# A change to a kernel

A Trainium2 kernel in Tile. Each change is traced through the code before it is run; then its result is given, and at the end why.

## The inputs

From the reference program:

~~~python
D_MODEL = 1024
BATCH = 1
SEQ = 1024
DEPTH = 1
N_MEM = 256
D_MIX = D_MODEL
D_A = D_MIX // 4
D_B = D_MIX // 4
D_C = D_MIX // 2
H_A = 4
H_B = 4
H_C = 4
DH_A = D_A // H_A
DH_B = D_B // H_B
DH_C = D_C // H_C
CHUNK = 128
CONV_B = 31
CONV_C = 4
CONV_F = 3
N_XHEADS = 4
DH_X = D_MODEL // N_XHEADS
D_FF = ((8 * D_MODEL // 3 + 255) // 256) * 256
D_IN = 2 * D_A + 2 * D_B + 2 * D_C + 2 * H_C
RMS_EPS = 1e-6
LN_EPS = 1e-5
kernel_name = "hybrid_gmlp_conformer_mlstm_trunk"
_drawn_inputs = setup_inputs
def setup_inputs(seed: int = 0) -> dict:
    key = jax.random.key(seed)
    ks = iter(jax.random.split(key, 48))
    def nrm(shape, scale):
        return jax.random.normal(next(ks), shape, jnp.float32) * scale
    L = DEPTH
    return {
        "x": nrm((BATCH, SEQ, D_MODEL), 1.0),
        "mem": nrm((BATCH, N_MEM, D_MODEL), 1.0),
        "norm_mix_g": 1.0 + nrm((L, D_MODEL), 0.02),
        "w_in": nrm((L, D_MODEL, D_IN), D_MODEL ** -0.5),
        "b_igate": nrm((L, H_C), 0.1),
        "b_fgate": jax.random.uniform(next(ks), (L, H_C), jnp.float32, 3.0, 6.0),
        "ln_a_g": 1.0 + nrm((L, D_A), 0.02),
        "ln_a_b": nrm((L, D_A), 0.02),
        "w_s": nrm((L, H_A, CHUNK, CHUNK), CHUNK ** -0.5),
        "b_s": 1.0 + nrm((L, H_A, CHUNK), 0.1),
        "conv_b_w": nrm((L, CONV_B, D_B), CONV_B ** -0.5),
        "conv_b_b": nrm((L, D_B), 0.02),
        "gn_b_g": 1.0 + nrm((L, D_B), 0.02),
        "gn_b_b": nrm((L, D_B), 0.02),
        "conv_c_w": nrm((L, CONV_C, D_C), CONV_C ** -0.5),
        "conv_c_b": nrm((L, D_C), 0.02),
        "w_q_c": nrm((L, H_C, DH_C, DH_C), DH_C ** -0.5),
        "w_k_c": nrm((L, H_C, DH_C, DH_C), DH_C ** -0.5),
        "w_v_c": nrm((L, H_C, DH_C, DH_C), DH_C ** -0.5),
        "hn_c_g": 1.0 + nrm((L, D_C), 0.02),
        "skip_c": 1.0 + nrm((L, D_C), 0.02),
        "w_out": nrm((L, D_MIX, D_MODEL), D_MIX ** -0.5),
        "norm_x_g": 1.0 + nrm((L, D_MODEL), 0.02),
        "norm_mem_g": 1.0 + nrm((L, D_MODEL), 0.02),
        "w_xq": nrm((L, D_MODEL, D_MODEL), D_MODEL ** -0.5),
        "w_xkv": nrm((L, D_MODEL, 2 * D_MODEL), D_MODEL ** -0.5),
        "w_xo": nrm((L, D_MODEL, D_MODEL), D_MODEL ** -0.5),
        "norm_ffn_g": 1.0 + nrm((L, D_MODEL), 0.02),
        "w_up": nrm((L, D_MODEL, 2 * D_FF), D_MODEL ** -0.5),
        "conv_f_w": nrm((L, CONV_F, D_FF), CONV_F ** -0.5),
        "conv_f_b": nrm((L, D_FF), 0.02),
        "w_down": nrm((L, D_FF, D_MODEL), D_FF ** -0.5),
        "final_g": 1.0 + nrm((D_MODEL,), 0.02),
    }
def setup_inputs(seed=0):
    import zlib
    import numpy as np
    out = dict(_drawn_inputs(seed))
    spreads = {}
    factors = {'norm_mix_g': 2.946,
     'b_igate': 192.335,
     'ln_a_g': 8.0,
     'ln_a_b': 8.0,
     'conv_b_b': 5.063,
     'gn_b_g': 8.0,
     'gn_b_b': 8.0,
     'conv_c_b': 4.638,
     'hn_c_g': 8.0,
     'skip_c': 8.0,
     'norm_x_g': 8.0,
     'norm_mem_g': 8.0,
     'norm_ffn_g': 13.346,
     'conv_f_b': 16.62,
     'final_g': 20.624}
    for name, (base, spread) in spreads.items():
        noise = np.random.default_rng([zlib.crc32(name.encode()), seed]).standard_normal(out[name].shape)
        drawn = base * np.exp(spread * noise) if base else spread * noise
        out[name] = __import__('jax').numpy.asarray(drawn.astype(out[name].dtype))
    for name, factor in factors.items():
        out[name] = (out[name] * factor).astype(out[name].dtype)
    return out
~~~

## The kernel

This version passes the check below. Parts that the changes do not touch are left out, as marked.

~~~python
from contextlib import ExitStack
import concourse.bass as bass
from concourse import mybir
from concourse.masks import make_identity
F32 = mybir.dt.float32
F32R = mybir.dt.float32r
AF = mybir.ActivationFunctionType
ALU = mybir.AluOpType
AX = mybir.AxisListType
PSUM = bass.MemoryType.PSUM
P = 128
D = 1024
KT = D // P
S = 1024
TN = 512
WARM = 11
TB = 512
NB = S // TB
NM = 256
NCH = S // P
HC = 4
NXH = 4
FF = 2816
NFF = FF // P
NCK = 2
NST = 8 * NCK
EPS_RMS = 1e-6
EPS_LN = 1e-5
LATER = 400
T4, T2 = 6, 4
YA, YB, YH = 4, 2, 4
SEQ = [("v",), ("gates",), ("conv", 0), ("conv", 1), ("head", 0), ("head", 1), ("out", 0), ("norm", 0),
       ("head", 2), ("u", 0), ("out", 1), ("out", 2), ("u", 1), ("norm", 1), ("head", 3), ("out", 3)]
TILES = dict(conv=lambda j: [4 + j, 6 + j], v=lambda: [2, 3], head=lambda j: [8 + j], out=lambda j: [12 + j],
             u=lambda j: [j])
XLOAD = [2, 3, 5, 7, 8, 9, 10, 11]
C_MIX, C_X, C_MEM, C_FFN, C_FIN = 0, 8, 16, 24, 32
C_CBW = 40
C_GNG = C_CBW + 62
C_GNB = C_GNG + 2
C_CCW = C_GNB + 2
C_CCB = C_CCW + 16
C_HNG = C_CCB + 4
C_SKIP = C_HNG + 4
C_CBB = C_SKIP + 4
C_CFW = C_CBB + 2
C_CFB = C_CFW + 3 * NFF
C_GATE = C_CFB + NFF
C_LNG = C_GATE + 8
C_LNB = C_LNG + 2
C_BS = C_LNB + 2
C_BM = C_BS + 256
C_SG = C_BM + 8
C_SN = C_SG + 2
C_ALL = C_SN + 4
HALF0, HALF1 = C_CBW, C_CBB
class Stream:
    def __init__(self, nc, pool, srcs, ahead):
        self.nc, self.pool, self.srcs, self.ahead = nc, pool, srcs, ahead
        self.made, self.at = [], 0
        self.raws, self.nraw = pool, 2
    def _issue(self, between=()):
        i = len(self.made)
        nc = self.nc
        src = self.srcs[i]
        raw = self.raws.tile([P, 1056], F32, tag="raw", name=f"raw{i}", bufs=self.nraw)
        if self.small(src):
            both = self.side.tile([P, 2, 512], F32R, tag="side", name=f"w{i}", bufs=2)
            hi, lo = both[:, 0], both[:, 1]
        else:
            hi = self.pool.tile([P, 1088], F32R, tag="whi", name=f"whi{i}")
            lo = self.pool.tile([P, 1088], F32R, tag="wlo", name=f"wlo{i}")
# ... lines 73 to 78 left out
        for j, (s, part) in enumerate(parts):
# ... lines 80 to 90 left out
    def small(src):
        return len(src.shape) == 3
    def fill(self):
        while len(self.made) < len(self.srcs):
            if sum(not self.small(src) for src in self.srcs[self.at:len(self.made)]) > self.ahead:
                break
            self._issue()
    def next(self):
        self.fill()
        self.at += 1
        return self.made[self.at - 1]
def trunk(ctx, tc, a, outT, outN):
    nc = tc.nc
    mm = nc.tensor.matmul
    V, A, G = nc.vector, nc.scalar, nc.gpsimd
    const = ctx.enter_context(tc.tile_pool(name="const", bufs=1))
    const.tile([P, 24], F32, name="pad")
    big = ctx.enter_context(tc.tile_pool(name="big", bufs=6))
    wstack = ExitStack()
    wst = wstack.enter_context(tc.tile_pool(name="wst", bufs=3))
    mixc = ExitStack()
    mconst = mixc.enter_context(tc.tile_pool(name="mconst", bufs=1))
    pacc = ctx.enter_context(tc.tile_pool(name="pacc", bufs=4, space=PSUM))
    pms = ctx.enter_context(tc.tile_pool(name="pms", bufs=4, space=PSUM))
    dram = ctx.enter_context(tc.tile_pool(name="dram", bufs=1, space=bass.MemoryType.DRAM))
    def acc_ps(name):
        return pacc.tile([P, TB], F32, tag="acc", name=name)
    def ms_ps(name):
        return pms.tile([P, TB], F32, tag="ms", name=name)
    start = ExitStack()
    sp = start.enter_context(tc.tile_pool(name="start", bufs=1))
    cst = const.tile([P, C_ALL], F32, name="cst")
    nc.sync.dma_start(out=cst[:, 0:C_CBW], in_=a["cst"][:, 0:C_CBW])
    memT = sp.tile([P, KT, NM], F32, name="memT")
    msrc = a["memT"].rearrange("(k p) m -> p k m", p=P)
    nc.sync.dma_start(out=memT[:, 0:2], in_=msrc[:, 0:2])
    wsT = mconst.tile([P, 4, P], F32, name="wsT")
    def col(c):
        return cst[:, c:c + 1]
    kvd = dram.tile([16, P, NM], F32, name="kvd")
# ... lines 131 to 140 left out
    def splitg(hi, lo, src, g):
        A.activation(out=hi, in_=src, func=AF.Identity, scale=g)
        V.scalar_tensor_tensor(out=lo, in0=src, scalar=g, in1=hi.bitcast(F32), op0=ALU.mult, op1=ALU.subtract)
    def split(hi, lo, src):
        A.copy(out=hi, in_=src)
        V.tensor_tensor(out=lo, in0=src, in1=hi.bitcast(F32), op=ALU.subtract)
    mhl = (sp.tile([P, KT, NM], F32R, name="mhi"), sp.tile([P, KT, NM], F32R, name="mlo"))
    def split_mem(ks):
        for k in ks:
            splitg(mhl[0][:, k], mhl[1][:, k], memT[:, k], col(C_MEM + k))
    def load_mem(k):
        nc.sync.dma_start(out=memT[:, k:k + 2], in_=msrc[:, k:k + 2])
    st.raws, st.nraw = sp, 4
    ones = const.tile([P, P], F32, name="ones")
    V.memset(ones, 1.0)
    ps = ms_ps("warm")
    for i in range(WARM):
        mm(ps[:, 0:P], lhsT=ones, rhs=ones, start=True, stop=True)
    scr = sp.tile([P, 1], F32, name="scr")
    A.activation(out=scr, in_=ones[:, 0:1], func=AF.Identity)
    split_mem(range(0, 2))
    st._issue([lambda: (load_mem(2), split_mem([2, 3])), lambda: (load_mem(4), split_mem([4, 5]))])
# ... lines 163 to 166 left out
    ident = const.tile([P, P], F32, name="ident")
    make_identity(nc, ident)
    onesr = const.tile([P, P], F32R, name="onesr")
    V.tensor_copy(out=onesr, in_=ones)
    mhalf = const.tile([P, 32], F32, name="mhalf")
    V.memset(mhalf, -0.5)
    def mm3(ps, w, x, ws, xs, first, last):
        mm(ps, lhsT=ws(w[0]), rhs=xs(x[0]), start=first, stop=False)
        mm(ps, lhsT=ws(w[0]), rhs=xs(x[1]), start=False, stop=False)
        mm(ps, lhsT=ws(w[1]), rhs=xs(x[0]), start=False, stop=last)
    def gemm(ps, w, x, ks=range(KT)):
        ks = list(ks)
        for i, k in enumerate(ks):
            mm3(ps, w, x, lambda t: t[:, k * P:(k + 1) * P], lambda t: t[:, k, :], i == 0, i == len(ks) - 1)
    def rstd(dst, src, mul, eps, n, pool, t=None):
        t = pool.tile([P, 32], F32, tag="rstd", name="rstd", bufs=2) if t is None else t
        V.tensor_scalar(out=t[:, :n], in0=src, scalar1=mul, scalar2=eps, op0=ALU.mult, op1=ALU.add)
        G.tensor_tensor(out=dst, in0=t[:, :n], in1=mhalf[:, :n], op=ALU.pow)
    def sumsq(acc, src, first, pool, eng=G):
        if first:
            A.activation(out=acc, in_=src, func=AF.Square)
        else:
            n = acc.shape[-1]
            sq = pool.tile([P, TB], F32, tag="sq", name="sq", bufs=2)
            A.activation(out=sq[:, :n], in_=src, func=AF.Square)
            eng.tensor_tensor(out=acc, in0=acc, in1=sq[:, :n], op=ALU.add)
    def rms_tok(rs, accs, nt, pool, spare=None):
        ps = ms_ps("ssq")
        for t in range(nt):
            for i, acc in enumerate(accs):
                mm(ps[:, t:t + 1], lhsT=acc[:, t * P:(t + 1) * P], rhs=ones[:, 0:1], start=i == 0,
                   stop=i == len(accs) - 1)
        rstd(rs, ps[:, 0:nt], 1.0 / D, EPS_RMS, nt, pool, spare)
    def rms_bc(dst, rs, nt, pool, tag="sq", dpool=None):
        ps = ms_ps("rsb")
        dg = (dpool or pool).tile([P, 4, P], F32, tag=tag, name="dg", bufs=dict(sq=2, t=3, t2=T2, u=4)[tag])
        V.tensor_tensor(out=dg[:, 0:nt], in0=ident[:, None, :].to_broadcast([P, nt, P]),
                        in1=rs[:, 0:nt, None].to_broadcast([P, nt, P]), op=ALU.mult)
        mm(ps[:, :nt * P], lhsT=ones, rhs=dg[:, 0:nt, :].rearrange("p t c -> p (t c)"), start=True, stop=True)
        if dst is None:
            return ps[:, :nt * P]
        A.copy(out=dst, in_=ps[:, :nt * P])
    x = [big.tile([P, KT, TB], F32, tag="b16", name=f"x{b}") for b in range(NB)]
    xsrc = a["xT"].rearrange("(k p) t -> p k t", p=P)
    sqm = sp.tile([P, NM], F32, name="sqm")
    for k in range(KT):
        sumsq(sqm, memT[:, k], k == 0, sp)
    rsm = sp.tile([P, 2], F32, name="rsm")
    rsmb = sp.tile([P, NM], F32, name="rsmb")
    rs1 = const.tile([P, NCH], F32, name="rs1")
    rsb = const.tile([P, NB, TB], F32, name="rsb")
    hn = [(big.tile([P, KT, TB], F32R, tag="b16", name=f"h1hi{b}"),
           big.tile([P, KT, TB], F32R, tag="b16", name=f"h1lo{b}")) for b in range(NB)]
    sqx = [sp.tile([P, TB], F32, name=f"sqx{b}") for b in range(NB)]
    wait = []
    for n in range(16):
        w = st.next()
        if n in XLOAD:
# ... lines 225 to 230 left out
        if n < 8:
            ps = acc_ps("kv")
            gemm(ps[:, :NM], w, mhl)
            def put(n=n, ps=ps):
                kv = rsb[:, n // 2 % 2, n % 2 * NM:(n % 2 + 1) * NM]
                V.tensor_tensor(out=kv, in0=ps[:, :NM], in1=rsmb, op=ALU.mult)
                nc.scalar.dma_start(out=kvd[4 * (n // 2) + n % 2], in_=kv)
            wait.append(put)
        else:
            if n == 8:
                pv = [ms_ps("pv0"), ms_ps("pv1"), acc_ps("pv2"), acc_ps("pv3")]
            k = n - 8
            for i, ps in enumerate(pv):
                m, f = i // 2, i % 2
                mm3(ps, mhl, w, lambda t: t[:, k, m * P:(m + 1) * P], lambda t: t[:, f * TB:(f + 1) * TB],
                    k == 0, k == KT - 1)
        if n == 1:
            rms_tok(rsm, [sqm], 2, sp)
        if n == 2:
            rms_bc(rsmb, rsm, 2, sp)
        if n > 1:
            for f in wait:
                f()
            wait = []
        if n == 12:
            st.raws, st.nraw = wst, 2
        if n - 2 in XLOAD:
            k = XLOAD.index(n - 2)
            for b in range(NB):
                splitg(hn[b][0][:, k], hn[b][1][:, k], x[b][:, k], col(C_MIX + k))
                sumsq(sqx[b], x[b][:, k], k == 0, sp)
    for i, ps in enumerate(pv):
        m, f = i // 2, i % 2
        vs = rsb[:, f] if m == 0 else sp.tile([P, TB], F32, tag="sq", name="vs", bufs=2)
        A.activation(out=vs, in_=ps, func=AF.Identity, scale=rsm[:, m:m + 1])
        for j in range(2):
            nc.scalar.dma_start(out=kvd[4 * (2 * f + j) + 2 + m], in_=vs[:, j * NM:(j + 1) * NM])
    for b in range(NB):
        rms_tok(rs1[:, 4 * b:4 * b + 4], [sqx[b]], 4, sp)
    blk64 = mconst.tile([P, P], F32, name="blk64")
    V.memset(blk64, 0.0)
    V.memset(blk64[0:64, 0:64], 1.0 / 64)
    V.memset(blk64[64:128, 64:128], 1.0 / 64)
    bm = cst[0:32, C_BM:C_BM + 8]
    selg = mconst.tile([16, P], F32R, name="selg")
    for g in range(2):
        V.tensor_scalar(out=selg[:, 64 * g:64 * g + 64], in0=ones[0:16, 0:64], scalar1=cst[0:16, C_SG + g:C_SG + g + 1],
                        scalar2=None, op0=ALU.mult)
    seln = mconst.tile([64, 4, P], F32R, name="seln")
    for h in range(4):
        V.tensor_scalar(out=seln[:, h], in0=ones[0:64, :], scalar1=cst[0:64, C_SN + h:C_SN + h + 1], scalar2=None,
                        op0=ALU.mult)
    V.tensor_scalar(out=cst[:, HALF0:HALF1], in0=cst[:, HALF0:HALF1], scalar1=0.5, scalar2=None, op0=ALU.mult)
    start.close()
    mix = ExitStack()
    mp = mix.enter_context(tc.tile_pool(name="mix", bufs=2, reuse_waits="tile"))
    def t4(name, bufs=None):
        return mp.tile([P, 1040], F32, tag="t4", name=name, bufs=T4)
    def t2(name):
        return mp.tile([P, TB], F32, tag="t2", name=name, bufs=T2)
# ... lines 291 to 293 left out
    y = [big.tile([P, KT, TB], F32, tag="b16", name=f"y{b}") for b in range(NB)]
    def small(name, n, p=P, bufs=1):
        return mp.tile([p, n], F32, name=name, bufs=bufs)
    emt, atok, wg, dec = small("emt", 32), small("atok", 32), small("wg", 32), small("dec", 32)
    mb = small("mb", 64)
    Mb = mp.tile([64, NCH, P], F32R, name="Mb", bufs=1)
    def blockrows(dst, src):
        n = src.shape[0]
        V.tensor_tensor(out=dst, in0=src[:, None, :].to_broadcast([n, NCH, P]),
                        in1=bm[0:n, :, None].to_broadcast([n, NCH, P]), op=ALU.mult)
    gif = small("gif", 64)
    def gating():
        itok, ftok = gif[:, 0:32], gif[:, 32:64]
        lab, lmn, lf = small("lab", 32), small("lmn", 32), small("lf", 32)
        A.activation(out=lab, in_=ftok, func=AF.Abs)
        A.activation(out=lab, in_=lab, func=AF.Exp, scale=-1.0)
        A.activation(out=lab, in_=lab, func=AF.Ln, bias=ones[:, 0:1])
        V.tensor_scalar(out=lmn, in0=ftok, scalar1=0.0, scalar2=None, op0=ALU.min)
        V.tensor_tensor(out=lf, in0=lmn, in1=lab, op=ALU.subtract)
        yield
        ps = ms_ps("grow")
# ... lines 315 to 317 left out
        A.copy(out=grow, in_=ps[0:32, 0:256])
        gx = t2("gx")
        bc, ar, cm, Mr = (gx[0:32, i * P:(i + 1) * P] for i in range(4))
        V.tensor_tensor_scan(out=bc, data0=ones[0:32, :], data1=grow[:, P:], initial=0.0, op0=ALU.mult, op1=ALU.add)
        V.tensor_tensor(out=ar, in0=grow[:, 0:P], in1=bc, op=ALU.subtract)
        V.tensor_tensor_scan(out=cm, data0=ar, data1=ar, initial=-3.0e38, op0=ALU.max, op1=ALU.max)
        yield
        ps = ms_ps("r1")
# ... lines 326 to 328 left out
        A.copy(out=r1, in_=ps[0:1, 0:64])
# ... lines 330 to 339 left out
        ps = ms_ps("mb")
        mm(ps[:, 0:64], lhsT=ones[0:1, :], rhs=r2, start=True, stop=True)
        A.copy(out=mb, in_=ps[:, 0:64])
        ps = ms_ps("mc")
        mm(ps[0:32, 0:1], lhsT=r2[:, 0:32], rhs=ones[0:1, 0:1], start=True, stop=True)
        mcol = small("mcol", 1, 32)
        A.copy(out=mcol, in_=ps[0:32, 0:1])
# ... lines 347 to 349 left out
        ps = ms_ps("tk")
        nc.tensor.transpose(ps[:, 0:32], bc, ident[0:32, 0:32])
        nc.tensor.transpose(ps[:, 32:64], ar, ident[0:32, 0:32])
        A.activation(out=emt, in_=ps[:, 0:32], func=AF.Exp, scale=-1.0)
        A.copy(out=atok, in_=ps[:, 32:64])
        V.tensor_tensor(out=wg, in0=atok, in1=mb[:, 32:64], op=ALU.subtract)
        A.activation(out=wg, in_=wg, func=AF.Exp)
        V.tensor_tensor(out=dec, in0=mb[:, 0:32], in1=mb[:, 32:64], op=ALU.subtract)
        A.activation(out=dec, in_=dec, func=AF.Exp)
        Mh = mp.tile([32, P], F32R, tag="mhgh", name="Mh", bufs=1)
# ... lines 360 to 364 left out
    def flush():
        todo, deferred[:] = deferred[:], []
        for f in todo:
            f()
    def staged(gen):
        def step():
            try:
                next(gen)
            except StopIteration:
                return
            deferred.append(step)
        step()
    def ztile(evac):
        w = st.next()
        for b in range(NB):
            ps = acc_ps("z")
            gemm(ps, w, hn[b])
            evac(b, ps)
            flush()
    def scaled(dst, b, ps):
        V.tensor_tensor(out=dst, in0=ps, in1=rsb[:, b], op=ALU.mult)
    def silu2(dst, u, th):
        V.scalar_tensor_tensor(out=dst, in0=th, scalar=1.0, in1=u, op0=ALU.add, op1=ALU.mult)
    def head(j):
        r0 = 8 * j
        wqkv = mp.tile([P, 3, P], F32, tag="wqkv", name="wqkv", bufs=2)
# ... lines 391 to 393 left out
        def qk():
            ps = ms_ps("qk")
            mm(ps[:, 0:P], lhsT=wqkv[:, 0], rhs=wqkv[:, 1], start=True, stop=True)
            A.activation(out=wqkv[:, 0], in_=ps[:, 0:P], func=AF.Copy, scale=float(P) ** -0.5)
# ... lines 398 to 431 left out
        def oc_evac(b, ps):
            bs = slice(b * TB, (b + 1) * TB)
            scaled(oc[:, bs], b, ps)
            A.activation(out=oc[:, bs], in_=oc[:, bs], func=AF.Tanh, scale=0.5)
# ... lines 436 to 464 left out
        st6 = mp.tile([P, NCH, 6], F32, tag="st6", name="st6")
        mv = mp.tile([P, NCH, 2], F32, tag="mv", name="mv")
        C = None
        for g0, g1 in ((0, 3), (3, 6), (6, 8)):
# ... lines 469 to 475 left out
            for c in range(g0, g1):
# ... lines 477 to 479 left out
                if c < NCH - 1:
                    Cn = mp.tile([P, 129], F32, tag="C", name="C", bufs=3)
# ... lines 482 to 486 left out
                    C = Cn
# ... lines 488 to 492 left out
    def head_out(j, oc, oc_evac, num3, mv):
        r0 = 8 * j
        ztile(oc_evac)
        dm = mp.tile([P, NCH], F32, tag="dm", name="dm")
# ... lines 497 to 500 left out
        vr = mp.tile([P, NCH], F32, tag="vr", name="vr")
        V.tensor_tensor(out=vr, in0=mv[:, :, 1], in1=dm, op=ALU.mult)
        V.tensor_tensor(out=vr, in0=vr, in1=dm, op=ALU.mult)
        rr = mp.tile([P, NCH], F32, tag="rr", name="rr")
        rstd(rr, vr, 1.0, EPS_LN, NCH, mp)
        V.tensor_tensor(out=rr, in0=rr, in1=dm, op=ALU.mult)
        mr = mp.tile([P, NCH], F32, tag="mr", name="mr")
# ... lines 508 to 511 left out
        def finish_head():
            for _ in range(YH):
                yield
            for b in range(NB):
                ps = ms_ps("hT")
                for c in range(4):
                    nc.tensor.transpose(ps[:, c * P:(c + 1) * P], num3[:, 4 * b + c, 0:P], ident)
                yj = y[b][:, 4 + j]
                A.activation(out=yj, in_=yj, func=AF.Copy, scale=col(C_SKIP + j))
                V.scalar_tensor_tensor(out=yj, in0=ps, scalar=col(C_HNG + j), in1=yj, op0=ALU.mult, op1=ALU.add)
                V.scalar_tensor_tensor(out=yj, in0=oc[:, b * TB:(b + 1) * TB], scalar=1.0, in1=yj,
                                       op0=ALU.add, op1=ALU.mult)
        staged(finish_head())
    gv = mp.tile([P, 2, NCH], F32, name="gv", bufs=1)
    gr = small("gr", 16)
    grT = small("grT", P, 16)
    geo = mp.tile([P, 2, 16], F32, name="geo", bufs=1)
# ... lines 529 to 532 left out
    def cb(name):
        return mp.tile([P, 1056], F32, tag="cb", name=name, bufs=4)
    def pairs(v):
        return v.rearrange("p (m e) -> p m e", e=2)
    def conv_b(j):
        at = cb("a")
        yp = cb("yp")
        X = [yp[:, 0:528], yp[:, 528:1056]]
# ... lines 541 to 543 left out
        def g_evac(b, ps):
            th = t2("gth")
            scaled(th, b, ps)
            A.activation(out=th, in_=th, func=AF.Tanh, scale=0.5)
            silu2(yp.rearrange("p (e m) -> p m e", e=2)[:, 15 + b * 256:15 + (b + 1) * 256],
                  pairs(at[:, b * TB:(b + 1) * TB]), pairs(th))
# ... lines 550 to 554 left out
        u = [pairs(y[b][:, 2 + j]) for b in range(NB)]
        def taps(dst, src, ws, first=None):
            for i, wk in enumerate(ws):
                if i == 0 and first is None:
                    V.tensor_scalar(out=dst, in0=src[:, 0:TB], scalar1=wk, scalar2=None, op0=ALU.mult)
                else:
                    V.scalar_tensor_tensor(out=dst, in0=src[:, i:i + TB], scalar=wk, in1=dst, op0=ALU.mult,
                                           op1=ALU.subtract if i == 0 else ALU.add)
        with tc.high_priority(offset=-LATER):
# ... lines 564 to 576 left out
    def conv_b_out(j):
        def mean(b):
            u = y[b][:, 2 + j]
            ps = ms_ps("gnm")
            mm(ps, lhsT=blk64, rhs=u, start=True, stop=True)
            V.tensor_tensor(out=u, in0=u, in1=ps, op=ALU.subtract)
            sq = mp.tile([P, TB], F32, tag="tb", name="gsq", bufs=1)
            A.activation(out=sq, in_=u, func=AF.Square)
            return sq
        def var(b, sq):
            ps = ms_ps("gnv")
            for c in range(4):
                mm(ps[:, 2 * c:2 * c + 2], lhsT=sq[:, c * P:(c + 1) * P], rhs=blk64[:, 0:P:64], start=True, stop=True)
            V.tensor_copy(out=gv[:, :, 4 * b:4 * b + 4], in_=ps[:, 0:8].rearrange("p (c g) -> p g c", g=2))
        def finish_b():
# ... lines 592 to 601 left out
            gh = mp.tile([32, P], F32R, tag="mhgh", name="gh", bufs=1)[0:16]
# ... lines 603 to 605 left out
            for src in (gh.bitcast(F32), grT):
                g = mp.tile([P, 1040], F32R, tag="t4", name="Gb", bufs=T4)[0:16, 0:S]
# ... lines 608 to 611 left out
            for b in range(NB):
# ... lines 613 to 618 left out
                th = mp.tile([P, TB], F32, tag="tb", name="bth", bufs=1)
# ... lines 620 to 623 left out
    def gmlp():
        vt = [t4("vt0"), t4("vt1")]
        vt4 = [v[:, 0:1024].rearrange("p (c d) -> p c d", c=4) for v in vt]
        st6 = mp.tile([P, NCH, 6], F32, tag="st6", name="st6")
        mv = mp.tile([P, NCH, 2], F32, tag="mv", name="mv")
        wv2 = [st.next() for _ in range(2)]
        def bcast():
            yield
            for b in range(NB):
                rms_bc(rsb[:, b], rs1[:, 4 * b:4 * b + 4], 4, mp, "t2")
                yield
# ... lines 635 to 651 left out
        rv = mp.tile([P, NCH], F32, tag="rr", name="rv")
# ... lines 653 to 656 left out
        bs2 = mp.tile([P, 2, P], F32, name="bs2", bufs=1)
        ps = ms_ps("ws")
# ... lines 659 to 664 left out
        def spatial(b):
            for j in range(2):
                ps = ms_ps("sT")
                for c in range(4):
                    for i in range(2):
                        h = 2 * j + i
                        mm(ps[64 * i:64 * i + 64, c * P:(c + 1) * P], lhsT=vt4[b][:, c, 64 * h:64 * h + 64],
                           rhs=wsT[:, h], start=True, stop=True)
                V.scalar_tensor_tensor(out=y[b][:, j].rearrange("p (c t) -> p c t", c=4),
                                       in0=ps.rearrange("p (c t) -> p c t", c=4),
                                       scalar=col(C_LNG + j), in1=bs2[:, None, j].to_broadcast([P, 4, P]),
                                       op0=ALU.mult, op1=ALU.add)
        def finish_a():
            for _ in range(YA):
                yield
            for b in range(NB):
                spatial(b)
                yield
        staged(finish_a())
    def gmlp_out(j, b, ps):
        t = t2("gl")
        scaled(t, b, ps)
        A.activation(out=t, in_=t, func=AF.Gelu)
        V.tensor_tensor(out=y[b][:, j], in0=t, in1=y[b][:, j], op=ALU.mult)
    made = {}
    def make_head(j):
        made[j] = head(j)
# ... lines 692 to 700 left out
    ap = att.enter_context(tc.tile_pool(name="att", bufs=2, reuse_waits="tile"))
    st.side = ap
    def new_hl(name, b):
        return (big.tile([P, KT, TB], F32R, tag="b16", name=f"{name}hi{b}"),
                big.tile([P, KT, TB], F32R, tag="b16", name=f"{name}lo{b}"))
    def resid(b, n, ps, s=slice(0, TB)):
        V.tensor_tensor(out=h[b][:, n, s], in0=h[b][:, n, s], in1=ps, op=ALU.add)
    korder = [6, 1, 0, 2, 4, 5, 7, 3]
    rs2 = const.tile([P, NCH], F32, name="rs2")
    rsn = const.tile([P, NCH], F32, name="rsn")
    yhl, h, h2 = [], [], []
    def split_y(b, i):
        k = korder[i]
        split(yhl[b][0][:, k], yhl[b][1][:, k], y[b][:, k])
    def split_h(b, n):
        splitg(h2[b][0][:, n], h2[b][1][:, n], h[b][:, n], col(C_X + n))
    def q_part(b, d, wq, q):
        ps = acc_ps("q")
        gemm(ps, wq[d], h2[b])
        t = ap.tile([P, 2, TB], F32R, tag="q", name="q", bufs=6)
        split(t[:, 0], t[:, 1], ps)
        q[b].append((t[:, 0], t[:, 1]))
# ... lines 723 to 725 left out
    def load_h(b, n):
        nc.sync.dma_start(out=h[b][:, n], in_=xsrc[:, n, b * TB:(b + 1) * TB])
    h.append(big.tile([P, KT, TB], F32, tag="b16", name="h0"))
    yhl.append(new_hl("y", 1))
    def scales2(b, sqa):
        bs = slice(4 * b, 4 * b + 4)
        rms_tok(rs2[:, bs], [sqa], 4, ap)
        V.tensor_scalar(out=rsn[:, bs], in0=rs2[:, bs], scalar1=-1.0 / 16, scalar2=None, op0=ALU.mult)
        V.tensor_scalar(out=rs2[:, bs], in0=rs2[:, bs], scalar1=1.0 / 16, scalar2=None, op0=ALU.mult)
    sq2 = [rsb[:, b] for b in range(NB)]
    for b in range(NB):
# ... lines 737 to 753 left out
        if b == 0:
            h.append(big.tile([P, KT, TB], F32, tag="b16", name="h1"))
    for n in range(KT):
        split_h(1, n)
    ORDER = ["P1", "P6", "P5", "P7", "P2", "P4", "P3"]
    pending = []
    def catch_up():
        todo, pending[:] = pending[:], []
        for f in todo:
            f()
    def scores(b, q, kT):
        pT = (ap.tile([P, 2, TB], F32R, tag="phi", name="phi"), ap.tile([P, 2, TB], F32R, tag="plo", name="plo"))
        pt = []
        for t2 in range(2):
# ... lines 768 to 776 left out
            mx = ap.tile([P, 2], F32, tag="mx", name="mx")
            V.tensor_reduce(out=mx, in_=ps3, axis=AX.X, op=ALU.max)
            V.tensor_tensor(out=mx, in0=mx, in1=rsn[:, 4 * b + 2 * t2:4 * b + 2 * t2 + 2], op=ALU.mult)
            pr = ap.tile([P, 2, NM], F32, tag="pr", name="pr")
            sm = ap.tile([P, 2], F32, tag="sm", name="sm")
# ... lines 782 to 788 left out
            def turn(t2=t2, pr=pr):
                if t2 == 0:
                    pt.extend([ms_ps("pt0"), ms_ps("pt1")])
                for i in range(2):
                    for m in range(2):
                        t = 2 * t2 + i
                        nc.tensor.transpose(pt[m][:, t * P:(t + 1) * P], pr[:, i, m * P:(m + 1) * P], ident)
                if t2 == 1:
                    for m in range(2):
                        split(pT[0][:, m], pT[1][:, m], pt[m])
            pending.append(turn)
        return pT
    def att_out(b, Bt, pT, last=None, hook=None):
        for n in range(KT):
            if n == 4:
                catch_up()
            if n == 2 and hook is not None:
                hook()
            ps = acc_ps("ao")
            for m in range(2):
                mm3(ps, Bt, pT[m], lambda t: t[:, m, n * P:(n + 1) * P], lambda t: t, m == 0, m == 1)
            resid(b, n, ps)
            if last is not None:
                last(n)
    NSH = NXH - 1
    od = {p: dram.tile([P, NSH, TB], F32, name=f"od{p}") for p in ORDER}
    o3d = dram.tile([P, 2, TB], F32, name="o3d")
    def o_tile(name, n=4):
        return ap.tile([P, TB], F32, tag=f"o{n}", name=name, bufs=n)
    def o_part(hd, b, v, pT, o):
        for d in range(2):
# ... lines 820 to 822 left out
            if hd == NSH and b == 0:
                t = ap.tile([P, 2, TB], F32R, tag="q", name="o3", bufs=6)
# ... lines 825 to 834 left out
        def put(p, t):
            (nc.sync if hd == NSH - 1 else nc.gpsimd).dma_start(out=od[p][:, hd], in_=t)
# ... lines 837 to 859 left out
    for n in range(NSH - 1):
# ... lines 861 to 864 left out
        for b in range(NB):
            q_part(0, b, w, nq)
            pT.append(scores(b, q[b], kT))
        for b in range(NB):
            q_part(1, b, w, nq)
# ... lines 870 to 876 left out
    for b in range(NB):
        q_part(0, b, w, nq)
        pT.append(scores(b, q[b], kT))
    o_part(NSH - 1, 0, v, pT[0], o)
    kT = st.next()
# ... lines 882 to 884 left out
    w3 = big.tile([P, 2, 2, D], F32R, tag="b16", name="w3")
    for d in range(2):
        raw = wst.tile([P, 1056], F32, tag="raw", name="w3r", bufs=2)
# ... lines 888 to 893 left out
    o_part(NSH, 0, v, p3[0], o)
    p3.append(scores(1, nq[1], kT))
    att_out(0, (w3[:, 0], w3[:, 1]), [(o[d, 0][:, 0], o[d, 0][:, 1]) for d in range(2)])
    os_at = tc.cur_priority
    o_part(NSH, 1, v, p3[1], o)
    hd = [[dram.tile([P, TB], F32, name=f"hd{b}{n}") for n in range(KT)] for b in range(NB)]
    sq3 = [[rsb[:, b]] for b in range(NB)]
    rs3 = const.tile([P, NCH], F32, name="rs3")
    def scales3(b, pool, tag):
        bs = slice(4 * b, 4 * b + 4)
        rms_tok(rs3[:, bs], sq3[b], 4, pool)
        pending.append(lambda: rms_bc(rsb[:, b], rs3[:, bs], 4, pool, tag))
    def keep(b, new_tile, lone):
        done = []
        def last(n):
            nc.sync.dma_start(out=hd[b][n], in_=h[b][:, n])
            sq = new_tile() if done else sq3[b][0]
            A.activation(out=sq, in_=h[b][:, n], func=AF.Square)
            if len(done) >= KT - lone:
                sq3[b].append(sq)
            elif done:
                G.tensor_tensor(out=sq3[b][0], in0=sq3[b][0], in1=sq, op=ALU.add)
            done.append(n)
        return last
    att.close()
    wstack.close()
    fo = ExitStack()
    fp = {tag: fo.enter_context(tc.tile_pool(name=f"f{tag}", bufs=2, reuse_waits="tile"))
          for tag in ("w2", "s", "raw", "u")}
    fp["w1"] = fp["u"]
    fx = {p: fo.enter_context(tc.tile_pool(name=f"fx{p}", bufs=1, reuse_waits="tile")) for p in ("P4", "P3", "P2")}
    rs4 = const.tile([P, 4], F32, name="rs4")
    HB = TB
    W2 = dict(P1=("A", 0), P2=("A", 1), P6=("S", 0), P5=("S", 1), P7=("R", 0), P3=("R", 1), P4=("Z", 0))
    BANK = dict(P1="X", P2="X", P6="Y", P7="Y", P4="Y", P5="Z", P3="Z")
    def op_tile(name, extra=False):
        t = (opx if extra else big).tile([P, 2, 4, HB], F32R, tag="x16" if extra else "b16", name=name)
        return t[:, 0], t[:, 1]
    def fill_op(op, src, k0=0, k1=4):
        A.copy(out=op[0][:, k0:k1], in_=src)
        V.tensor_tensor(out=op[1][:, k0:k1], in0=src, in1=op[0][:, k0:k1].bitcast(F32), op=ALU.subtract)
    class Unit:
        def __init__(self, pool, name, load, take, nk=4, nraw=3):
            self.pool, self.name, self.load, self.take = pool, name, load, take
            self.width, self.nraw = nk * P, nraw
            self.w, self.ps, self.u3 = {}, {}, None
        def tile(self, tag, bufs, n, dt=F32):
            return self.pool[tag].tile([P, n, self.width] if dt == F32 else [P, 2, n, self.width], dt, tag=tag,
                                  name=f"{tag}{self.name}", bufs=bufs)
        def fetch(self):
            self.raw = [self.tile("raw", self.nraw, 2) for i in range(2)]
            for i in range(2):
                self.load(i, self.raw[i])
        def part(self, key, src, n, t=None):
            t = t or self.tile(f"w{n}", 4 if n == 2 else 1, n, F32R)
            A.copy(out=t[:, 0], in_=src)
            V.tensor_tensor(out=t[:, 1], in0=src, in1=t[:, 0].bitcast(F32), op=ALU.subtract)
            self.w[key] = t
        def prep_a(self):
            self.part("A", self.raw[0], 2)
        def prep_s(self):
            r, v = self.raw
            s = self.tile("s", 1 if self.nraw == 2 else 2, 2)
            V.tensor_tensor(out=s[:, 1], in0=v[:, 0], in1=v[:, 1], op=ALU.add)
            V.tensor_tensor(out=s[:, 0], in0=s[:, 1], in1=r[:, 0], op=ALU.subtract)
            self.part("S", s, 2)
            self.s = s
        def prep_r(self):
            r, v = self.raw
            s = r if self.nraw == 2 else self.tile("s", 2, 2)
            V.tensor_tensor(out=s[:, 0], in0=r[:, 0], in1=v[:, 0], op=ALU.subtract)
            V.tensor_tensor(out=s[:, 1], in0=r[:, 1], in1=self.s[:, 0], op=ALU.subtract)
            self.part("R", s, 2)
        def prep_z(self):
            self.part("Z", self.raw[1][:, 1:2], 1)
        def prod(self, p, op):
            bank = BANK[p]
            first = p in ("P1", "P6", "P5")
            if first:
                self.ps[bank] = ms_ps(f"{bank}{self.name}") if bank == "Z" else acc_ps(f"{bank}{self.name}")
            ps = self.ps[bank]
            key, i = W2[p]
            w = self.w[key][:, :, i]
            n = op[0].shape[1]
            for k in range(n):
                for j, (wi, xi) in enumerate(((0, 0), (0, 1), (1, 0))):
                    mm(ps, lhsT=w[:, wi, k * P:(k + 1) * P], rhs=op[xi][:, k], start=first and k == 0 and j == 0,
                       stop=k == n - 1 and j == 2, skip_group_check=True)
            self.take(self, p)
    UB = [6]
    def u_tile(name):
        return fp["u"].tile([P, HB], F32, tag="u", name=name, bufs=UB[0])
    def sums(u, p, c11, c12, c21, c22):
        ps = u.ps[BANK[p]]
# ... lines 988 to 1003 left out
    def part_in(hi, lo, src):
        nc.sync.dma_start(out=lo.bitcast(F32), in_=src)
        def part():
            A.copy(out=hi, in_=lo.bitcast(F32))
            V.tensor_tensor(out=lo, in0=lo.bitcast(F32), in1=hi.bitcast(F32), op=ALU.subtract)
        return part
    loaded = []
    def behind(n):
        while len(loaded) > n:
            loaded.pop(0)()
    def run(u, nxt, ops, hooks={}, order=ORDER):
# ... lines 1015 to 1029 left out
        def load(i, raw):
            nc.sync.dma_start(out=raw.rearrange("p a b -> p (a b)"), in_=a["w_ox"][j + 4 * i])
        def add(b, n, x):
            V.tensor_tensor(out=h[b][:, n], in0=h[b][:, n], in1=x, op=ALU.add)
# ... lines 1034 to 1061 left out
    keep0 = keep(0, lambda: u_tile("sq"), 2)
    ounits = [ox_unit(j) for j in range(4)]
    with tc.high_priority(offset=tc.cur_priority - ox_at):
        ounits[0].fetch()
        ounits[0].prep_a()
    with tc.high_priority(offset=tc.cur_priority - os_at):
# ... lines 1068 to 1070 left out
    OX = ("P1", "P6", "P5", "P7", "P4", "P2", "P3")
    for i, p in enumerate(OX):
        pool, tag = (fx[p], "x") if p in fx else (big, "b16")
        t = pool.tile([P, 2, NSH, HB], F32R, tag=tag, name=f"o{p}")
# ... lines 1075 to 1084 left out
    def get_o3():
        t = big.tile([P, 2, 2, TB], F32R, tag="b16", name="o3")
        loaded.append(part_in(t[:, 0], t[:, 1], o3d))
        lastw["o"] = [(t[:, 0, d], t[:, 1, d]) for d in range(2)]
    def get_w3():
        t = big.tile([P, 2, 2, D], F32R, tag="b16", name="w3")
        for d in range(2):
            for c in (slice(0, HB), slice(HB, D)):
                raw = u_tile("w3r")
                nc.sync.dma_start(out=raw, in_=a["w_xo"][d][:, c])
                loaded.append(lambda d=d, c=c, raw=raw: split(t[:, 0, d, c], t[:, 1, d, c], raw))
        lastw["w"] = t[:, 0], t[:, 1]
    run(ounits[3], None, ops, dict(P1=get_o3, P6=get_w3, P7=lambda: behind(4), P2=lambda: behind(2),
                                   P4=lambda: behind(0)), ("P1", "P6", "P7", "P2", "P4"))
    rms_tok(rs3[:, 0:4], sq3[0], 4, None, u_tile("rstd"))
    norm_at = tc.cur_priority
    for p in ("P5", "P3"):
# ... lines 1102 to 1106 left out
    opx = ffn.enter_context(tc.tile_pool(name="opx", bufs=1, reuse_waits="tile"))
    ffn.enter_context(tc.tile_pool(name="rpad", bufs=1, side="right")).tile([P, 56], F32, name="rpad")
    fp = {tag: ffn.enter_context(tc.tile_pool(name=f"g{tag}", bufs=2, reuse_waits="tile", side=side))
          for tag, side in (("raw", "right"), ("w2", "right"), ("u", "left"))}
    fp["s"] = fp["w1"] = fp["u"]
    ups = ExitStack()
    up = ups.enter_context(tc.tile_pool(name="up", bufs=2, reuse_waits="tile"))
    gp = up.tile([P, 2 + S], F32, name="gp", bufs=1)
    G.memset(gp[:, 0:2], 0.0)
    gd = [{p: dram.tile([P, 4, HB], F32, name=f"gd{c}{p}") for p in ORDER} for c in range(NCK)]
    gr = [dram.tile([P, S], F32, name=f"gr{f}") for f in range(NST, NFF)]
    gate = {}
    def glu(f):
        cv = up.tile([P, S], F32, tag="cv", name="cv")
        A.activation(out=cv, in_=gp[:, 0:S], func=AF.Identity, scale=col(C_CFW + 3 * f), bias=col(C_CFB + f))
# ... lines 1122 to 1124 left out
        A.activation(out=cv, in_=cv, func=AF.Gelu)
# ... lines 1126 to 1130 left out
        if f % 2 == 1:
# ... lines 1132 to 1134 left out
            def put(p, t):
                nc.sync.dma_start(out=gd[c][p][:, m], in_=t)
            def t_tile(name):
                return up.tile([P, HB], F32, tag="t", name=name, bufs=3)
# ... lines 1139 to 1152 left out
    def up_unit(f):
        def load(i, raw):
            nc.sync.dma_start(out=raw.rearrange("p a b -> p (a b)"), in_=a["w_up"][f + i * NFF])
        def val():
            if f not in gate:
                gate[f] = up.tile([P, S], F32, tag="val", name="val", bufs=1)
            return gate[f]
        def take(u, p):
            sums(u, p, lambda: gp[:, 2:2 + HB], lambda: gp[:, 2 + HB:2 + S], lambda: val()[:, 0:HB],
                 lambda: val()[:, HB:S])
            if p == "P3":
                glu(f)
        return Unit(fp, f"u{f}", load, take)
    units = [up_unit(f) for f in range(NFF)]
    def norm(b, n):
        V.scalar_tensor_tensor(out=h[b][:, n], in0=h[b][:, n], scalar=col(C_FFN + n), in1=rsb[:, b],
                               op0=ALU.mult, op1=ALU.mult)
    def tsub(out, x, y):
        V.tensor_tensor(out=out, in0=x, in1=y, op=ALU.subtract)
    def fill(op, src, halves=((0, 2), (2, 4))):
        for k0, k1 in halves:
            fill_op(op, src[:, k0:k1], k0, k1)
    u0, u1 = units[0:2]
    with tc.high_priority(offset=tc.cur_priority - glu_at):
        for u in (u0, u1):
            u.fetch()
    first = u1.tile("w2", 4, 2, F32R)
    with tc.high_priority(offset=tc.cur_priority - part_at):
        u0.part("A", u0.raw[0], 2)
        u0.part("V", u0.raw[1], 2)
    def plain(u, key, kb, op, ps):
        w = u.w[key][:, :, kb]
        for k in range(4):
            for j, (wi, xi) in enumerate(((0, 0), (0, 1), (1, 0))):
                mm(ps, lhsT=w[:, wi, k * P:(k + 1) * P], rhs=op[xi][:, k], start=kb == 0 and k == 0 and j == 0,
                   stop=kb == 1 and k == 3 and j == 2)
    def pair(u, kb, op, pss):
        for key, ps in zip("AV", pss):
            plain(u, key, kb, op, ps)
    def banks(u):
        return [acc_ps(f"{key}{u.name}") for key in "AV"]
    def scale0():
        with tc.high_priority(offset=tc.cur_priority - norm_at):
            rms_bc(rsb[:, 0], rs3[:, 0:4], 4, up, "u", fp["u"])
    ops = {}
    att_out(1, lastw["w"], lastw["o"], keep(1, lambda: up.tile([P, HB], F32, tag="t", name="sq", bufs=3), 3), scale0)
    ops["P1"], ops["P2"] = op_tile("oB11"), op_tile("oB21")
    for q, p in ((0, "P1"), (4, "P2")):
        with tc.high_priority(offset=tc.cur_priority - norm_at if q == 0 else 0):
            for k in range(0, 4, 2):
                for n in (q + k, q + k + 1):
                    norm(0, n)
                fill_op(ops[p], h[0][:, q + k:q + k + 2], k, k + 2)
    u1.part("A", u1.raw[0], 2, first)
    u1.part("V", u1.raw[1], 2)
    c0 = [ms_ps(f"{key}u0") for key in "AV"]
    plain(u0, "A", 0, ops["P1"], c0[0])
    scales3(1, up, "t")
# ... lines 1211 to 1214 left out
    val0 = up.tile([P, S], F32, tag="val", name="val", bufs=1)
    A.copy(out=gp[:, 2:2 + HB], in_=c0[0])
    A.copy(out=val0[:, 0:HB], in_=c0[1])
    B12, ops["P3"] = op_tile("oB12"), op_tile("oB22")
    for q, op in ((0, B12), (4, ops["P3"])):
        for k in range(0, 4, 2):
            for n in (q + k, q + k + 1):
                norm(1, n)
            fill_op(op, h[1][:, q + k:q + k + 2], k, k + 2)
    c1 = banks(u1)
    pair(u1, 0, ops["P1"], c1)
    pair(u1, 1, ops["P2"], c1)
    held = [up.tile([P, HB], F32, tag="t", name="held", bufs=3) for _ in range(2)]
    for t, ps in zip(held, c1):
        A.copy(out=t, in_=ps)
    units[2].fetch()
    d0, d1 = banks(u0), banks(u1)
    pair(u0, 0, B12, d0)
    for k in (0, 2):
        tsub(h[0][:, k:k + 2], h[1][:, k:k + 2], h[0][:, k:k + 2])
    ops["P5"] = op_tile("oT1", True)
    fill(ops["P5"], h[0][:, 0:4])
    for k in (0, 2):
# ... lines 1238 to 1240 left out
    t4s = [u_tile("t4") for _ in range(4)]
    for k, t in enumerate(t4s):
        tsub(t, h[0][:, 4 + k], h[1][:, 4 + k])
    pair(u1, 0, B12, d1)
    ops["P6"] = op_tile("oT2")
    fill(ops["P6"], h[1][:, 4:8])
    pair(u0, 1, ops["P3"], d0)
    A.copy(out=gp[:, 2 + HB:2 + S], in_=d0[0])
    A.copy(out=val0[:, HB:S], in_=d0[1])
    units[2].prep_s()
    ops["P7"] = op_tile("oT3")
    fill(ops["P7"], h[1][:, 0:4])
    pair(u1, 1, ops["P3"], d1)
    gate[0] = val0
    glu(0)
    ops["P4"] = op_tile("oT4")
    for k, t in enumerate(t4s):
        fill_op(ops["P4"], t[:, None], k, k + 1)
    A.copy(out=gp[:, 2:2 + HB], in_=held[0])
    A.copy(out=gp[:, 2 + HB:2 + S], in_=d1[0])
    val1 = up.tile([P, S], F32, tag="val", name="val", bufs=1)
    A.copy(out=val1[:, 0:HB], in_=held[1])
    A.copy(out=val1[:, HB:S], in_=d1[1])
# ... lines 1264 to 1267 left out
    def down_unit(c, j):
        def load(i, raw):
            nc.sync.dma_start(out=raw.rearrange("p a b -> p (a b)"), in_=a["w_dn"][c, j + 4 * i])
        def take(u, p):
            made = {}
            def out(b, n):
                def f():
                    made[b, n] = dn.tile([P, HB], F32, tag="c", name="c", bufs=3)
                    return made[b, n]
                return f
            sums(u, p, out(0, j), out(1, j), out(0, j + 4), out(1, j + 4))
            for (b, n), t in made.items():
                G.dma_start(out=hd[b][n], in_=t, accum_op=ALU.add)
        return Unit(fp, f"d{c}{j}", load, take)
    dunits = [down_unit(c, j) for c in range(NCK) for j in range(4)]
    def refill(c, new):
        def hook(p):
            def f():
                new[p] = op_tile(f"g{c}{p}", p == "P6")
                loaded.append(part_in(*new[p], gd[c][p]))
                behind(2)
            return f
        return {p: hook(p) for p in ORDER}
# ... lines 1291 to 1296 left out
    fw = fin.enter_context(tc.tile_pool(name="fw", bufs=2, reuse_waits="tile"))
    dns = ExitStack()
    dn = dns.enter_context(tc.tile_pool(name="dn", bufs=2, reuse_waits="tile"))
    ws, gts, wraw = [], [], []
    NR = NFF - NST
    def w_in_last():
        raw = fp["raw"].tile([P, 2, HB], F32, tag="raw", name="rw", bufs=3)
        w1 = raw.rearrange("p a b -> p (a b)")
        i = len(wraw)
        nc.sync.dma_start(out=w1, in_=a["w_down"][NST + i])
        wraw.append(w1)
    def w_part():
        i = len(ws)
        t = (fw if i < 2 else fp["w2"]).tile([P, 2, 2, HB], F32R, tag="w2", name="wf", bufs=2 if i < 2 else 4)
        w = t.rearrange("p a b c -> p a (b c)")
        A.copy(out=w[:, 0], in_=wraw[i])
        V.tensor_tensor(out=w[:, 1], in0=wraw[i], in1=w[:, 0].bitcast(F32), op=ALU.subtract)
        ws.append((w[:, 0], w[:, 1]))
    def g_in_last(n=1):
        gt = big.tile([P, 2, 2, S], F32R, tag="b16", name="gt")
        for i in range(2):
            loaded.append(part_in(gt[:, 0, i], gt[:, 1, i], gr[2 * len(gts) + i]))
        gts.append((gt[:, 0], gt[:, 1]))
# ... lines 1320 to 1331 left out
    fe = fin.enter_context(tc.tile_pool(name="fin", bufs=2, reuse_waits="tile"))
    h = [big.tile([P, KT, TB], F32, tag="b16", name=f"hf{b}") for b in range(NB)]
# ... lines 1334 to 1337 left out
    def take_up():
        todo, later[:] = later[:], []
        for f in todo:
            f()
    def finish(sqa):
        rms_tok(rs4, [sqa], 4, fe)
        o = big.tile([P, KT, TB], F32, tag="b16", name="o")
        def write():
            ps = rms_bc(None, rs4, 4, fe)
            for n in range(KT):
                V.scalar_tensor_tensor(out=o[:, n], in0=h[0][:, n], scalar=col(C_FIN + n), in1=ps,
                                       op0=ALU.mult, op1=ALU.mult)
                nc.sync.dma_start(out=outT[n * P:(n + 1) * P], in_=o[:, n])
        later.append(write)
    sqa = fe.tile([P, TB], F32, name="sqf", bufs=1)
# ... lines 1353 to 1362 left out
    gfin = fp["raw"].tile([P, 2, HB], F32, tag="raw", name="gfin", bufs=3).rearrange("p a b -> p (a b)")
    nc.sync.dma_start(out=gfin, in_=a["gfin"])
    ht = opx.tile([P, 4, D], F32, tag="x16", name="ht")
# ... lines 1366 to 1372 left out
    for i in range(4):
        t = TB + i * P
        ss = fe.tile([P, 5], F32, tag="ss", name="ss")
# ... lines 1376 to 1391 left out
        A.activation(out=h0, in_=h0, func=AF.Copy, scale=ss[:, 4:5])
# ... lines 1393 to 1401 left out
    def cols(v):
        return v.reshape(-1, P).T
    def ntiles(w):
        k, n = w.shape
        return np.ascontiguousarray(w.reshape(k // P, P, n // P, P).transpose(2, 1, 0, 3)).reshape(n // P, P, k)
    def full(v):
        return np.broadcast_to(v, (P,) + v.shape).reshape(P, -1)
# ... lines 1409 to 1448 left out
def kernel(**inputs):
# ... lines 1450 to 1455 left out
    args = {k: nc.dram_tensor(k, v.shape, mybir.dt.from_np(v.dtype), kind="ExternalInput").ap()
            for k, v in arrays.items()}
    outT = nc.dram_tensor("outT", (D, S - TN), F32, kind="ExternalOutput").ap()
    outN = nc.dram_tensor("outN", (TN, D), F32, kind="ExternalOutput").ap()
# ... lines 1460 to 1466 left out
~~~

## The check

Each version is built for the chip and then run in the instruction-level simulator with its race detector on. The run must end, and the outputs must be finite and agree with the reference within bounds. A version can fail by a data race, a semaphore race, a deadlock, NaN or inf, wrong values, a read of memory that it has not written, or a refusal by the build. The simulator fills memory that was never written with NaN and refuses most reads of bytes that still belong to an earlier tile. Tile gives a tile its slot at its first write; tiles of one tag take their slots in the order in which the code first writes them, while other ready work may be reordered; a deadlock over slots is found when the kernel is built.

## Change 1, to the kernel above

~~~diff
--- before.py
+++ after.py
@@ -192,10 +192,10 @@
             eng.tensor_tensor(out=acc, in0=acc, in1=sq[:, :n], op=ALU.add)
     def rms_tok(rs, accs, nt, pool, spare=None):
         ps = ms_ps("ssq")
-        for t in range(nt):
-            for i, acc in enumerate(accs):
+        for i, acc in enumerate(accs):
+            for t in range(nt):
                 mm(ps[:, t:t + 1], lhsT=acc[:, t * P:(t + 1) * P], rhs=ones[:, 0:1], start=i == 0,
-                   stop=i == len(accs) - 1)
+                   stop=i == len(accs) - 1, skip_group_check=True)
         rstd(rs, ps[:, 0:nt], 1.0 / D, EPS_RMS, nt, pool, spare)
     def rms_bc(dst, rs, nt, pool, tag="sq", dpool=None):
         ps = ms_ps("rsb")
@@ -218,7 +218,7 @@
     hn = [(big.tile([P, KT, TB], F32R, tag="b16", name=f"h1hi{b}"),
            big.tile([P, KT, TB], F32R, tag="b16", name=f"h1lo{b}")) for b in range(NB)]
     sqx = [sp.tile([P, TB], F32, name=f"sqx{b}") for b in range(NB)]
-    wait = []
+    wait, lone = [], [[], []]
     for n in range(16):
         w = st.next()
         if n in XLOAD:
@@ -258,7 +258,12 @@
             k = XLOAD.index(n - 2)
             for b in range(NB):
                 splitg(hn[b][0][:, k], hn[b][1][:, k], x[b][:, k], col(C_MIX + k))
-                sumsq(sqx[b], x[b][:, k], k == 0, sp)
+                if k < KT - 2:
+                    sumsq(sqx[b], x[b][:, k], k == 0, sp)
+                else:
+                    sq = sp.tile([P, TB], F32, tag="sql", name="sql", bufs=4)
+                    A.activation(out=sq, in_=x[b][:, k], func=AF.Square)
+                    lone[b].append(sq)
     for i, ps in enumerate(pv):
         m, f = i // 2, i % 2
         vs = rsb[:, f] if m == 0 else sp.tile([P, TB], F32, tag="sq", name="vs", bufs=2)
@@ -266,7 +271,7 @@
         for j in range(2):
             nc.scalar.dma_start(out=kvd[4 * (2 * f + j) + 2 + m], in_=vs[:, j * NM:(j + 1) * NM])
     for b in range(NB):
-        rms_tok(rs1[:, 4 * b:4 * b + 4], [sqx[b]], 4, sp)
+        rms_tok(rs1[:, 4 * b:4 * b + 4], [sqx[b]] + lone[b], 4, sp)
     blk64 = mconst.tile([P, P], F32, name="blk64")
     V.memset(blk64, 0.0)
     V.memset(blk64[0:64, 0:64], 1.0 / 64)
@@ -944,8 +949,8 @@
             self.raw = [self.tile("raw", self.nraw, 2) for i in range(2)]
             for i in range(2):
                 self.load(i, self.raw[i])
-        def part(self, key, src, n, t=None):
-            t = t or self.tile(f"w{n}", 4 if n == 2 else 1, n, F32R)
+        def part(self, key, src, n):
+            t = self.tile(f"w{n}", 4 if n == 2 else 1, n, F32R)
             A.copy(out=t[:, 0], in_=src)
             V.tensor_tensor(out=t[:, 1], in0=src, in1=t[:, 0].bitcast(F32), op=ALU.subtract)
             self.w[key] = t
@@ -1176,7 +1181,8 @@
     with tc.high_priority(offset=tc.cur_priority - glu_at):
         for u in (u0, u1):
             u.fetch()
-    first = u1.tile("w2", 4, 2, F32R)
+    with tc.high_priority(offset=-100):
+        u1.part("A", u1.raw[0], 2)
     with tc.high_priority(offset=tc.cur_priority - part_at):
         u0.part("A", u0.raw[0], 2)
         u0.part("V", u0.raw[1], 2)
@@ -1203,7 +1209,6 @@
                 for n in (q + k, q + k + 1):
                     norm(0, n)
                 fill_op(ops[p], h[0][:, q + k:q + k + 2], k, k + 2)
-    u1.part("A", u1.raw[0], 2, first)
     u1.part("V", u1.raw[1], 2)
     c0 = [ms_ps(f"{key}u0") for key in "AV"]
     plain(u0, "A", 0, ops["P1"], c0[0])
~~~

### Trace

1. The diff, hunk by hunk.
 - Hunk 1, `rms_tok`: the loops swap, so `acc` is outer and the token column `t` is inner. `start=i == 0` is kept and `skip_group_check=True` is added. It touches PSUM tag "ms", one bank, columns 0 to nt-1.
 - Hunk 2: `lone = [[], []]` is added beside `wait`.
 - Hunk 3: for k = 6 and 7 the square goes to a new tile, tag "sql", pool `sp`, 4 bufs of [128,512] fp32, and is appended to `lone[b]`.
 - Hunk 4: `rms_tok` for `rs1` gets `[sqx[b]] + lone[b]`, three accumulators.
 - Hunk 5: `Unit.part` loses its `t` parameter.
 - Hunk 6: the reservation `first = u1.tile(...)` becomes `u1.part("A", u1.raw[0], 2)` under `high_priority(offset=-100)`, ahead of u0's parts.
 - Hunk 7: the late `u1.part("A", ..., first)` is removed.

2. Hunk 1, facts. `ps = ms_ps("ssq")` is [128,512] fp32, 2048 bytes, one whole bank. Each `mm(ps[:, t:t + 1], lhsT=acc[:, t * P:(t + 1) * P], ...)` has a 128-column stationary operand, so it writes 128 partitions, all four quadrants, and one column. Per the Trainium skill's PSUM page, a matmul with the first flag clears the written-bits over the whole 2 KiB bank on the quadrants it writes, leaving the data. A matmul without the flag adds where the bit is set and overwrites where it is clear.

3. Old order with three accumulators. Column 0: start, add, add. Column 1: start clears column 0's bits, but column 0 is already complete and its data stays. Column 3 ends the same way. At no time are two groups open together, so the old order is sound.

4. New order with one accumulator, as in `rms_tok(rsm, [sqm], 2, sp)`, `scales2` and `finish`. Only i = 0 runs. Every column is written once with start, and clearing the other columns' bits does not alter their data. These calls give the same numbers as before.

5. New order with three accumulators, nt = 4, block 0 of `rs1`.
 - i = 0, t = 0: start; bits cleared, column 0 = S0 (from `sqx`), bit 0 set.
 - i = 0, t = 1: start; bit 0 cleared, column 1 = S0, bit 1 set.
 - i = 0, t = 2: start; bit 1 cleared, bit 2 set.
 - i = 0, t = 3: start; bit 2 cleared, bit 3 set. Columns 0 to 2 hold S0 with clear bits.
 - i = 1, t = 0: no start, bit 0 clear, so column 0 is overwritten with S1 and its bit set. The same happens to columns 1 and 2.
 - i = 1, t = 3: bit 3 set, so S0 + S1.
 - i = 2: all bits set; columns 0 to 2 become S1 + S2, column 3 becomes S0 + S1 + S2.
 Three of the four token groups lose S0. Matmuls start and complete in program order on TensorE, so this holds on every schedule.

6. Does something report it or restore it? `skip_group_check=True` switches off the check of open groups for these matmuls, and no memset or re-add follows; the next line is `rstd(rs, ps[:, 0:nt], ...)`. The same page says such a lost partial sum raises no error.

7. Size of the loss at `rs1`. `sqx[b]` now sums k = 0 to 5 and `lone[b]` holds k = 6 and 7. Inputs `x` are drawn with unit scale, so columns 0 to 2 see about 2/8 of the sum of squares. The rstd, `(sum / 1024 + eps) ** -0.5`, comes out about 2 times too large for 384 of every 512 tokens. The values stay positive and finite, so no NaN follows from this line.

8. Where `rs1` goes. `bcast` runs `rms_bc(rsb[:, b], rs1[:, 4 * b:4 * b + 4], ...)`, and `scaled` multiplies projection results by `rsb[:, b]`. The factor 2 enters tanh and gelu arguments, and so the mixing output added to the residual.

9. The second multi-accumulator call, already in the passing code. `keep(0, ..., 2)` appends squares to `sq3[b]` once `len(done) >= KT - lone`, that is for the last two tiles; `keep(1, ..., 3)` for three. `rms_tok(rs3[:, 0:4], sq3[0], 4, ...)` therefore passes three accumulators and `scales3(1, ...)` four. The trace of step 5 applies: columns 0 to 2 lose the main sum `sq3[b][0]`, which holds 6/8 and 5/8 of the squares. The FFN input `norm(b, n)`, scaled by `rsb[:, b]`, is about 2 and 1.6 times too large for those tokens.

10. Could the closing RMS norm hide it? The final norm rescales a whole token, but the error changes the weight of one branch against the residual and passes through GELU, so it is not a common factor. It remains.

11. Hunk 3, the new tiles. `XLOAD.index(n - 2)` gives k = 6 at n = 12 and k = 7 at n = 13. Two blocks each make four "sql" tiles for four slots, so no reuse occurs. Each is written by `A.activation(out=sq, ...)` before `rms_tok` reads it, and `start.close()` comes after the reads. k = 0 still goes through `sumsq(..., k == 0, sp)`, so `sqx` is initialised.

12. Space of hunk 3: 8192 bytes more in `sp`. Printed tiles at that time: const 8024, big 98304, wst 34560, mconst 5120, sp 51980 + 8192, total 206180 of about 212,800. Some lines are left out, but the printed sum leaves about 6,600 bytes.

13. The names. `keep` has its own parameter `lone`, so the new list does not reach it. All printed calls of `part` after the change pass three arguments.

14. Hunks 6 and 7, slots. Tag "w2" has 4 bufs, and the first writes are now u1 A, u0 A, u0 V, u1 V: four tiles for four slots. Does tag "raw", 3 bufs, close a cycle? The four fetches need four tiles for three slots, so u1.raw[1] waits until `u1.part("A", ...)` or one of u0's parts has freed one of them. The u1 part reads u1.raw[0], the third tile, which needs no release by u0. There is no cycle in the printed lines, only a possible delay of u0's parts.

15. Weighing. The lost partial sums in `rms_tok` are certain, finite and silent; they are first met at `rs1` and again at `rs3`. Nothing in the other hunks fails earlier. The forecast is that the run ends and the outputs differ from the reference far beyond any reasonable bound.

Verdict before the run: it gives wrong values (chance of passing: 3 in 100).

### Result

The version produced NaN or inf.

~~~text
NonfiniteError: dt.float32@nM_1649_set:[[512, 128], [1, 128]]_acted has 105 nonfinite elements, 0.640869140625%
~~~

## Trying a fix

Step 5 found it. `nM_1649_set` spans 128 by 128 elements; 105 nonfinite are 0.640869140625%. It likely lies in the mLSTM gating, on left-out lines, where step 7's doubled scale likely overflows an exponential. The bank needs one clearing start; setting it there keeps the new order.

~~~diff
--- before.py
+++ after.py
@@ -195,5 +195,5 @@
         for i, acc in enumerate(accs):
             for t in range(nt):
-                mm(ps[:, t:t + 1], lhsT=acc[:, t * P:(t + 1) * P], rhs=ones[:, 0:1], start=i == 0,
+                mm(ps[:, t:t + 1], lhsT=acc[:, t * P:(t + 1) * P], rhs=ones[:, 0:1], start=i == 0 and t == 0,
                    stop=i == len(accs) - 1, skip_group_check=True)
         rstd(rs, ps[:, 0:nt], 1.0 / D, EPS_RMS, nt, pool, spare)
~~~

Only the first matmul clears the bank; columns 1 to nt-1 find clear bits and overwrite, and every later accumulator adds, so `rs1` and `rs3` hold full sums. No tile or byte is added. The build already accepted the slots, including the moved u1 part. The remaining risk is a later fault, after the gating, that the early stop hid, or an overflow with another origin. Chance of passing: 88 in 100.

The patched version passed the check.

The run confirms that one clearing start per bank removes the nonfinite values, and that the rest of the change passes with it in the simulator; the patched version was not run on a chip. The patch cures the fault, gives up no part of the change, and mends the `rs3` calls through the same line. That the nonfinite values are an overflow in the gating stays a guess at left-out lines: the line that makes `nM` is not printed, and no printed activation in `gating` spans 128 by 128 elements. No run tested the moved `u1.part` alone.

## Why change 1 failed

The Trainium skill's PSUM page decides it: a start matmul clears the written-bits, not the data, over its whole 2 KiB bank on the quadrants it writes, so only one of several groups open there may carry it. Before the change the outer `t` loop finished each column before the next start. By the same page a chip would lose the sums too, without an error.

The trace in hindsight. Steps 5 and 6 reached the real fault; the forecast failed in following it. Step 7 concluded "The values stay positive and finite, so no NaN follows from this line", which is true of `rs1` alone. Step 8 then listed only "tanh and gelu arguments" and assumed that the wrong scale meets bounded or mild functions.

The printed `gating` has exponentials and running sums: `bc` sums over 128 tokens, `ar` subtracts it, and `emt`, `wg` and `dec` go through `AF.Exp`. The inputs scale `norm_mix_g` by 2.946, so gate logits likely spread by about 3, or about 6 when doubled, around forget biases of 3 to 6. As a rough estimate, not run, the summed log-forget over a chunk grows in size from some tens to around 100, past the fp32 exponential limit near 88. That made NaN or inf a serious rival to wrong values, although the overflowing line itself is not printed. Step 15 carried the same mistake into the verdict when it called the lost sums "certain, finite and silent": they were certain, but the run did not stay finite.

Step 11 miscounts with "Two blocks each make four": each block makes two "sql" tiles, for k = 6 and 7, so four in all for four slots; its conclusion that no slot is reused is right.

To carry over. When several accumulation groups on disjoint columns are open at once in one PSUM bank and the same quadrants, check that only the first matmul there carries start, or that the region is set to zero beforehand and no matmul there carries it. Then follow any wrong scale into running sums and exponentials before choosing between wrong values and inf.
